# A change to a kernel

A Trainium2 kernel in Tile. Each change is traced through the code before it is run; then its result is given, and at the end why.

## The inputs

From the reference program:

~~~python
D_MODEL = 1024
BATCH = 1
SEQ = 256
DEPTH = 2
N_MEM = 256
N_MIXERS = 2
D_MIX = D_MODEL
ML_HEADS = 4
ML_HEAD_DIM = 192
ML_WIDTH = ML_HEADS * ML_HEAD_DIM
ML_CHUNK = 64
RG_WIDTH = 768
RG_BLOCKS = 8
RG_BLOCK_DIM = RG_WIDTH // RG_BLOCKS
RG_CONV = 4
RG_C = 8.0
XA_HEADS = 4
XA_HEAD_DIM = 64
XA_WIDTH = XA_HEADS * XA_HEAD_DIM
PEER_HEADS = 8
PEER_KEYS = 128
PEER_EXPERTS = PEER_KEYS * PEER_KEYS
PEER_HALF = 128
PEER_QDIM = 2 * PEER_HALF
PEER_TOPK = 16
PEER_TOK_BLOCK = 128
DN_ALPHA = (2 * DEPTH) ** 0.25
DN_BETA = (8 * DEPTH) ** -0.25
LN_EPS = 1e-5
N_A = (DEPTH + 1) // 2
N_B = DEPTH // 2
ML_IN = 4 * ML_WIDTH + 2 * ML_HEADS + XA_WIDTH
RG_IN = 2 * RG_WIDTH + XA_WIDTH
kernel_name = "hybrid_mlstm_rglru_peer_deepnorm"
~~~

The reference program's inputs, by name, type and shape:

~~~text
x: float32 [1, 256, 1024]
mem: float32 [1, 256, 1024]
mlstm_w_in: float32 [1, 1024, 3336]
mlstm_b_gates: float32 [1, 8]
mlstm_norm_g: float32 [1, 768]
rglru_w_in: float32 [1, 1024, 1792]
rglru_conv_w: float32 [1, 4, 768]
rglru_conv_b: float32 [1, 768]
rglru_w_a: float32 [1, 8, 96, 96]
rglru_b_a: float32 [1, 768]
rglru_w_x: float32 [1, 8, 96, 96]
rglru_b_x: float32 [1, 768]
rglru_lam: float32 [1, 768]
xattn_w_kv: float32 [2, 1024, 512]
w_out: float32 [2, 1024, 1024]
ln1_g: float32 [2, 1024]
ln1_b: float32 [2, 1024]
peer_w_q: float32 [2, 1024, 2048]
peer_subkeys: float32 [2, 2, 128, 128]
peer_u: float32 [2, 16384, 1024]
peer_v: float32 [2, 16384, 1024]
ln2_g: float32 [2, 1024]
ln2_b: float32 [2, 1024]
~~~

## The kernel

This version passes the check below. Parts that the changes do not touch are left out, as marked.

~~~python
import math
from contextlib import ExitStack
import concourse.bass as bass
import concourse.tile as tile
from concourse import mybir
F32 = mybir.dt.float32
F32R = mybir.dt.float32r
F16 = mybir.dt.float16
I32 = mybir.dt.int32
U32 = mybir.dt.uint32
AF = mybir.ActivationFunctionType
ALU = mybir.AluOpType
# ... lines 13 to 15 left out
P = 128
D = 1024
T = 256
DT = 8
ALPHA = 4.0 ** 0.25
EPS = 1e-5
GSCALE = 32768.0
N0 = 64
NEG = -1.0e30
SENT = -3.0e38
RAW_BUFS, HL_BUFS = 5, 3
POOL_COLS = 512
HALF_COLS = 384
STEP_US = 2.65
LATE = 4
EXTRA = 3
MIX_COLS = 0
GAP, GAP_R = 56, 8
FILL = (10, 5, 15)
EXTRAS = (EXTRA, 5)
NS = 64
# ... lines 37 to 55 stand in the diff
KMAP = [[(0, 0, ALL)], [(0, 1, LO), (1, 1, HI)], [(1, 0, ALL)], [(2, 0, ALL)], [(2, 1, LO), (3, 1, HI)], [(3, 0, ALL)]]
class Trunk:
    def __init__(self, ctx, tc, A, out):
        self.ctx, self.tc, self.nc, self.A, self.out = ctx, tc, tc.nc, A, out
        pool = lambda name, bufs=1, **k: ctx.enter_context(tc.tile_pool(name=name, bufs=bufs, **k))
        self.const = pool("const")
        self.raw = pool("raw", RAW_BUFS)
        self.hl = pool("hl", HL_BUFS)
        self.small = pool("small", 2)
        self.half_v = pool("half_v", space=DRAM).tile([P, 512], F32, name="half_v")
        self.ps = pool("ps", 8, space=PSUM)
        self.items = []
        self.st = None
# ... lines 69 to 71 left out
        self.kept = {}
        self.loaded, self.split = {}, {}
    def bank(self):
        return self.ps.tile([P, 512], F32, name="bank")
    def copy(self, dst, src, scale=1.0):
        self.flip = not self.flip
        if self.flip:
            self.nc.scalar.activation(dst, src, AF.Copy, scale=scale)
        elif scale == 1.0:
            self.nc.vector.tensor_copy(dst, src)
        else:
            self.nc.vector.tensor_scalar(dst, src, scale, None, op0=ALU.mult)
    def add(self, ap, n, dest=None, keep=None, cuts=1):
        self.items.append((ap, n, dest, keep, [slice(i * n // cuts, (i + 1) * n // cuts) for i in range(cuts)]))
    def pump(self, upto):
        nc = self.nc
        upto = min(upto, len(self.items))
        while self.n_split < upto:
# ... lines 90 to 92 left out
            r = self.loaded.pop(i)
            self.n_split += 1
            if keep is not None:
                self.kept[keep] = r
                continue
            if dest is PLAIN:
                self.split[i] = (r, None)
                continue
            if type(dest) is int:
                h, l = self.extra[dest]
            elif dest is None:
                h = self.hl.tile([P, D], F32R, name="wH")[:, :n]
                l = self.hl.tile([P, D], F32R, name="wL")[:, :n]
            else:
                h, l = dest()
            for c in cuts:
                (nc.vector.tensor_copy if self.cast_dve else nc.scalar.copy)(h[:, c], r[:, c])
# ... lines 110 to 115 left out
            elif k and self.chained:
# ... lines 117 to 120 left out
            elif k:
                nc.gpsimd.tensor_sub(l[:, :k], r[:, :k], h[:, :k].bitcast(F32))
            if k < n:
                rest = lambda l=l, r=r, h=h, c=slice(k, n): nc.vector.tensor_sub(l[:, c], r[:, c], h[:, c].bitcast(F32))
                self.put_off(rest) if self.put_off else rest()
            self.split[i] = (h, l)
            self.n_flight -= getattr(dest, "stage", None) is None
            self.load(len(self.items))
    def load(self, upto):
        while self.n_load < upto:
            ap, n, dest, _, cuts = self.items[self.n_load]
            stage = getattr(dest, "stage", None)
            if stage is None and self.n_flight == RAW_BUFS:
                break
            r = stage() if stage else self.raw.tile([P, D], F32, name="raw")[:, :n]
# ... lines 136 to 139 left out
            self.n_flight += stage is None
# ... lines 141 to 148 left out
    def next(self, ahead=HL_BUFS):
        while callable(self.items[self.n_got][2]) or self.items[self.n_got][3] is not None:
            self.pump(self.n_got + 1)
            self.split.pop(self.n_got, None)
            self.n_got += 1
        i = self.n_got
        if self.ahead:
            next(self.ahead, None)
        self.pump(i + ahead)
        self.n_got += 1
        self.tick()
        return self.split.pop(i)
# ... lines 161 to 173 left out
    def mm3(self, out, sH, sL, mH, mL, start, stop):
        mm = self.nc.tensor.matmul
        mm(out, sH, mH, start=start, stop=False, skip_group_check=True)
        mm(out, sH, mL, start=False, stop=False, skip_group_check=True)
        mm(out, sL, mH, start=False, stop=stop, skip_group_check=True)
# ... lines 179 to 188 left out
    def proj_n(self, splits, stat, order=range(DT), tail=0, extra=EXTRA, hook=(-1, None)):
# ... lines 190 to 192 left out
        late = []
        def products(tt, k, late):
            t = slice(tt * P, (tt + 1) * P)
            w = parts[tt][k]
            c0 = sum(parts[tt][:k])
            for n_, dt_, (h, l) in late:
                self.mm3(banks[tt][k][:, :w], sH[:, dt_, t], sL[:, dt_, t], h[:, c0:c0 + w], l[:, c0:c0 + w],
                         n_ == 0, n_ == last[tt])
        n_ring = DT - 2 - extra
        last = (DT - 1, DT - 1 - n_ring if tail else DT - 1)
        for n, dt in enumerate(order):
# ... lines 204 to 213 left out
            late = []
# ... lines 215 to 222 left out
        for n, part in enumerate(parts0):
# ... lines 224 to 235 left out
        for _ in range(n):
            self.nc.tensor.transpose(b[:, :P], self.ident, self.ident)
    def split_to(self, dH, dL, src, cast=None):
        (cast or self.nc.scalar.copy)(dH, src)
        self.nc.vector.tensor_sub(dL, src, dH.bitcast(F32))
    def fp32(self, out, lhsT, rhs, start=True, stop=True):
        self.nc.tensor.matmul(out, lhsT, rhs, start=start, stop=stop, skip_group_check=True)
    def constants(self):
        nc, A, c = self.nc, self.A, self.const
        self.xHL = c.tile([P, DT, 2 * T], F32R, name="xHL")
        self.xH, self.xL = self.xHL[:, :, :T], self.xHL[:, :, T:]
        self.x = c.tile([P, 2, D], F32, name="x")
        self.cp = c.tile([P, 6, 8], F32, name="cp")
        self.c8 = c.tile([P, 6], F32, name="c8")
        self.n8 = c.tile([P, 6], F32, name="n8")
        tmp = self.tc.tile_pool(name="setup", bufs=1)
# ... lines 252 to 254 left out
        self.ident_r = c.tile([P, P], F32R, name="ident")
        self.ident = self.ident_r.bitcast(F32)
# ... lines 257 to 263 left out
        self.eps = c.tile([P, 1], F32, name="eps")
        nc.vector.memset(self.eps, EPS)
        tmp.__exit__(None, None, None)
    def norm(self, y, last, early, fill=False):
        nc, x = self.nc, self.x
        alpha = ALPHA
        fine = early
        while "b" not in self.kept:
            self.pump(self.n_split + 1)
        g, b = self.kept["g"], self.kept["b"]
        st = self.st = self.st or self.small.tile([P, 2, 4, 6], F32, name="st", bufs=1)
        self.st = None
        mv = self.small.tile([P, 2, 2], F32, name="mv", bufs=1)
        rs = self.small.tile([P, 2], F32, name="rs", bufs=1)
        nm = self.small.tile([P, 2], F32, name="nm", bufs=1)
        Q = 256
        def add(tt, k):
            if fine and tt and k:
                q0, n = 1 + k, 1
            else:
                q0, n = 2 * k, 2
            xs = x[:, tt, q0 * Q:(q0 + n) * Q]
            nc.vector.scalar_tensor_tensor(xs, xs, alpha, y[tt][k][:, :n * Q], op0=ALU.mult, op1=ALU.add)
            return tt, q0, n
        def half(tt, q0, n):
            if fine and tt:
                for q in range(q0, q0 + n):
                    nc.vector.bn_stats(st[:, tt, q, :], x[:, tt, q * Q:(q + 1) * Q])
            else:
                nc.vector.bn_stats(st[:, tt, q0 // 2, :], x[:, tt, q0 * Q:(q0 + 2) * Q])
        def stats(tt):
            n = 4 if fine and tt else 2
            nc.vector.bn_aggr(mv[:, tt, :], st[:, tt, :n].rearrange("p a b -> p (a b)"))
            nc.scalar.activation(rs[:, tt:tt + 1], mv[:, tt, 1:2], AF.Sqrt, bias=self.eps)
        def root(tt):
            nc.vector.reciprocal(rs[:, tt:tt + 1], rs[:, tt:tt + 1])
        def center(tt, q, n):
            qs = slice(q * Q, (q + n) * Q)
            xs = x[:, tt, qs]
            nc.vector.scalar_tensor_tensor(xs, xs, mv[:, tt, 0:1], g[:, qs], op0=ALU.subtract, op1=ALU.mult)
        def spread(tt, q, n):
            qs = slice(q * Q, (q + n) * Q)
            xs = x[:, tt, qs]
            nc.vector.scalar_tensor_tensor(xs, xs, rs[:, tt:tt + 1], b[:, qs], op0=ALU.mult, op1=ALU.add)
        def scale(tt, q, n):
            center(tt, q, n), spread(tt, q, n)
        def scale_beside(q, n):
            xs = x[:, 0, q * Q:(q + n) * Q]
            nc.scalar.activation(xs, xs, AF.Identity, bias=nm[:, 0:1], scale=rs[:, 0:1])
            for p in range(q, q + n):
                qs = slice(p * Q, (p + 1) * Q)
                nc.gpsimd.tensor_mul(x[:, 0, qs], x[:, 0, qs], g[:, qs])
                nc.gpsimd.tensor_add(x[:, 0, qs], x[:, 0, qs], b[:, qs])
        def store(eng, tt, q, n):
            qs = slice(q * Q, (q + n) * Q)
            eng.dma_start(self.out[tt * P:(tt + 1) * P, qs], x[:, tt, qs])
        def turn(tt, q, n, late=None):
            p = self.bank()
            for j in range(2 * n):
                dt = 2 * q + j
                nc.tensor.transpose(p[:, j * P:(j + 1) * P], x[:, tt, dt * P:(dt + 1) * P], self.ident)
            t = slice(tt * P, (tt + 1) * P)
            ds = slice(2 * q, 2 * q + 2 * n)
            src = p[:, :2 * n * P].rearrange("p (a t) -> p a t", a=2 * n)
# ... lines 328 to 366 stand in the diff
        if alone:
            self.pool_cols = D
            self.pump(self.n_got + 3)
        half(*add(0, 0)), half(*add(0, 1)), stats(0)
        root(0)
        nc.vector.tensor_scalar(nm[:, 0:1], mv[:, 0, 0:1], rs[:, 0:1], -1.0, op0=ALU.mult, op1=ALU.mult)
        scale_beside(0, 1 if self.spare else 2)
        if early:
            if self.spare:
                scale(0, 1, 1)
            yield
            part = add(1, 0)
        half(*part)
        owed = []
        if early:
            self.pool_cols = D
            self.pump(self.n_got + 3 + bool(self.spare))
        self.pool_cols, self.put_off = 512 if self.spare else 0, owed.append
# ... lines 385 to 388 left out
        half(*add(1, 1))
        yield
        if alone:
            half(*add(1, 2)), stats(1)
            self.idle(FILL[0])
        if early:
            low = turn(0, 0, 2, True)
        if not alone:
            if early:
                half(*add(1, 2))
            stats(1)
        center(1, 0, 1)
        root(1)
        ps = [self.bank() for _ in range(2)]
        for dt in range(2):
            ds = slice(dt * P, (dt + 1) * P)
            nc.vector.scalar_tensor_tensor(x[:, 1, ds], x[:, 1, ds], rs[:, 1:2], b[:, ds], op0=ALU.mult, op1=ALU.add)
        if self.spare:
            next(self.spare)
        else:
            self.idle(FILL[1])
        for dt in range(2):
            nc.tensor.transpose(ps[dt][:, :P], x[:, 1, dt * P:(dt + 1) * P], self.ident)
            nc.scalar.copy(self.xH[:, dt, P:], ps[dt][:, :P])
        low()
# ... lines 414 to 416 left out
        if spare:
            next(spare)
        else:
            self.idle(FILL[1])
        owed.pop()()
        scale(1, 1, 1)
        def rest():
            yield
            if spare:
                next(spare, None)
            scale(0, 2, 2)
            turn(1, 1, 1)
            yield
            scale(1, 2, 2)
            self.release("g", "b")
            turn(0, 2, 2)
            yield
            turn(1, 2, 2)
            yield
            self.ahead = None
        self.ahead = rest()
    def mem_k(self, kb, dts, at, h, l):
        mH, mL = self.mem
        for n, dt in enumerate(dts):
            for j in range(2):
                o = at(n) + j * P
                self.mm3(kb[:, j * T:(j + 1) * T], h[:, o:o + P], l[:, o:o + P], mH[:, dt, :], mL[:, dt, :],
                         dt == 0 and j == 0, dt == DT - 1)
    def mem_v(self, vb, dts, at, h, l, first=0, last=DT - 1):
        mH, mL = self.mem
        for n, dt in enumerate(dts):
            vs = slice(at(n), at(n) + 256)
            for m in range(2):
                ms = slice(m * P, (m + 1) * P)
                self.mm3(vb[:, m * T:(m + 1) * T], mH[:, dt, ms], mL[:, dt, ms], h[:, vs], l[:, vs],
                         dt == first and m == 0, dt == last)
    def keep_k(self, kb):
        for e in range(2):
            es = slice(e * 64, (e + 1) * 64)
            self.copy(self.kmT[es, e], kb[es, :].rearrange("p (a b) -> p a b", a=2))
    def keep_v(self, vb, part=None):
# ... lines 458 to 471 left out
    def xattn_scores(self, w, xqT):
# ... lines 473 to 477 left out
        for tt in range(2):
# ... lines 479 to 483 left out
        def softmax():
# ... lines 485 to 490 left out
            for tt in range(2):
                for h in range(4):
                    s = banks[2 * tt + h // 2]
                    nc.scalar.activation(self.pr[:, h, tt, :], s[:, (h % 2) * T:(h % 2 + 1) * T], AF.Exp,
                                         bias=mx[:, tt, h:h + 1], scale=0.125, accum_out=sm[:, tt, h:h + 1])
# ... lines 496 to 525 left out
    def mlstm_layer(self):
        nc, tc, A = self.nc, self.tc, self.A
        with ExitStack() as ctx:
# ... lines 529 to 531 left out
            w.tile([P, 80], F32, name="gap")
            self.mixH = w.tile([P, DT, T], F32R, name="mixH")
            self.mixL = w.tile([P, DT, T], F32R, name="mixL")
            self.extra = [(w.tile([P, D], F32R, name=f"eH{i}"), w.tile([P, D], F32R, name=f"eL{i}"))
# ... lines 536 to 658 left out
            self.values1 = [w.tile([P, D], F32R, name=f"vals{z}") for z in "HL"]
# ... lines 660 to 667 left out
            def head_norm():
                st = w.tile([P, 2, 4, 6], F32, name="st0")
                mv = w.tile([P, 2, 4, 2], F32, name="mv0")
# ... lines 671 to 703 left out
            for k in range(2):
                for tt in range(2):
                    ks = slice(k * 384, (k + 1) * 384)
                    nc.scalar.activation(so[:, tt, ks], ob[tt][k][:, :384], AF.Sigmoid)
                    nc.vector.tensor_mul(hn[:, tt, ks], hn[:, tt, ks], so[:, tt, ks])
            def turn():
                for k in range(3):
                    p = self.bank()
                    for j in range(2):
                        for tt in range(2):
                            dt = 2 * k + j
                            nc.tensor.transpose(p[:, (2 * j + tt) * P:(2 * j + tt + 1) * P],
                                                hn[:, tt, dt * P:(dt + 1) * P], self.ident)
                    self.split_to(self.flat2(self.mixH, k), self.flat2(self.mixL, k), p)
            def ahead():
# ... lines 719 to 727 left out
    def rglru_layer(self):
        nc, tc, A = self.nc, self.tc, self.A
        with ExitStack() as ctx:
            bctx = ctx.enter_context(ExitStack())
            w = ctx.enter_context(tc.tile_pool(name="mix1", bufs=1))
            w.tile([P, GAP_R], F32, name="gap")
            self.extra = [(w.tile([P, D], F32R, name=f"eH{i}"), w.tile([P, D], F32R, name=f"eL{i}"))
# ... lines 735 to 737 left out
            cp = self.cp
# ... lines 739 to 744 left out
            for c in range(2):
                h, l = self.next()
                for dt in range(4 * c, 4 * c + 4):
                    for j in range(2):
                        cs = slice(dt % 4 * T + j * P, dt % 4 * T + (j + 1) * P)
# ... lines 750 to 754 left out
            wbH, wbL = [blk.tile([P, 28, P], F32R, name=f"wb{z}") for z in "HL"]
# ... lines 756 to 775 left out
            def conv():
                for i in range(0, 6, 2):
                    for e in range(2):
                        ps = xr[i // 2][:, e * T:(e + 1) * T]
                        nc.scalar.copy(xp[:, i + e, 4:], ps)
                        nc.scalar.activation(xc[:, i + e, :], ps, AF.Identity, bias=cp[:, i + e, 4:5],
                                             scale=cp[:, i + e, 3:4])
# ... lines 783 to 822 left out
            def root(b):
                nc.scalar.activation(fl(th, b), fl(th, b), AF.Sqrt, bias=self.tiny)
# ... lines 825 to 839 left out
            def low(b, tt):
                o = half(b, tt)
                nc.vector.tensor_sub(self.mixL[o], gt[o], self.mixH[o].bitcast(F32))
            def block(co):
                cis = lambda c: [ci for ci in range(6) if any(
                    max(96 * g, P * c) < min(96 * g + 96, P * c + P) and
                    max(96 * g, P * ci) < min(96 * g + 96, P * ci + P) for g in range(8))]
                k = sum(len(cis(c)) for c in range(co))
                b = self.bank()
                for z in range(2):
                    for n, ci in enumerate(cis(co)):
                        m = 2 * (k + n) + z
                        self.mm3(b[:, z * T:(z + 1) * T], wbH[:, m], wbL[:, m], self.mixH[:, ci, :], self.mixL[:, ci, :],
                                 n == 0 and z == 0, n == len(cis(co)) - 1)
                return b
            def gate(co, b):
                for z in range(2):
                    nc.scalar.activation(rr[:, z, co, :], b[:, z * T:(z + 1) * T], AF.Sigmoid,
                                         bias=cp[:, co, 5 + z:6 + z])
# ... lines 859 to 985 left out
    def lists(self, w, ef, gw):
        nc = self.nc
        rs = slice(P - NS, P)
        pk = w.tile([P, GROUPS, 2, NS], F32, name="pk")
        by = lambda a: a.rearrange("p (g s) -> p g s", g=GROUPS)
# ... lines 991 to 998 left out
    def few(self, rows, sums, coefs, acc):
# ... lines 1000 to 1007 left out
        for k in range(2 * NS):
            fetch(k + ring - 1)
            r, n = rows[k % ring], k % NS
            if k == NS:
# ... lines 1012 to 1014 left out
            if k < NS:
                nc.vector.tensor_tensor_reduce(r, r, rep, 1.0, 0.0, ALU.mult, ALU.add, sums[:, n:n + 1])
            elif n == 0:
                nc.vector.tensor_scalar(rep, r, c, None, op0=ALU.mult)
            else:
                nc.vector.scalar_tensor_tensor(acc[0] if n == NS - 1 else rep, r, c, rep, op0=ALU.mult, op1=ALU.add)
            yield
    def deal(self, few, rate):
        self.credit += rate
        if self.credit >= 1.0:
            next(few, None)
            self.credit -= 1.0
    def onehots(self, j):
# ... lines 1028 to 1034 left out
        nc.vector.tensor_tensor(flat(oh[:, 0:2]), two.rearrange("p z (q e t) -> p z q e t", q=2, t=2), pairs(self.gT[:, j]), op=ALU.mult)
        return oh
    def u_step(self):
        g = self.bank()
        h, l = self.next()
        if l is None:
            for dt in range(DT):
                self.fp32(g[:, :N], h[:, dt * P:(dt + 1) * P], self.xF[:, dt], dt == 0, dt == DT - 1)
# ... lines 1043 to 1045 left out
        mm = self.nc.tensor.matmul
        two = lambda a: a.rearrange("p (z t) -> p z t", z=2)
        for dt in range(DT):
            c = slice(dt * P, (dt + 1) * P)
            mm(two(g[:, :2 * N]), h[:, c], two(self.xHL[:, dt, :])[:, :, :N], start=dt == 0, stop=False, skip_group_check=True)
            mm(g[:, :N], l[:, c], self.xH[:, dt, :N], start=False, stop=False, skip_group_check=True)
        return g
    def low(self, g):
        b = self.lows.tile([P, T], F32R, name="low")
        self.nc.scalar.copy(b[:, :N], g[:, N:2 * N])
        return b
    def fold(self, g, b):
        self.nc.tensor.matmul(g[:, :N], self.ident_r, b[:, :N], start=False, stop=True, skip_group_check=True)
    def finish(self, lo, hi, j, g, wp):
        nc = self.nc
        t0 = 4 * j
        lead = g is None
        if not lead:
            self.gated(hi, j, min(t0, N), g)
        if wp is None:
            return
        wv = wp.rearrange("p (t e) -> p e t", t=4)
        ts = slice(t0, t0 + 4)
        n = j if lead else j + 1
        if n < P - N0:
            nc.scalar.activation(hi[:, n:, ts], wv[:, N0 + n:, :], AF.Copy, scale=1.0 / GSCALE)
        nc.vector.scalar_tensor_tensor(lo[:, :, ts], wv[:, :N0, :], 1.0 / GSCALE, lo[:, :, ts],
                                       op0=ALU.mult, op1=ALU.mult)
        nc.vector.scalar_tensor_tensor(hi[:, :n, ts], wv[:, N0:N0 + n, :], 1.0 / GSCALE,
                                       hi[:, :n, ts], op0=ALU.mult, op1=ALU.mult)
    def gated(self, hi, j, t0, g):
        nc = self.nc
        gl = g[:, :N]
        if t0 < N:
            nc.scalar.activation(hi[:, j, t0:], gl[:, t0:], AF.Gelu)
        if t0:
            nc.scalar.activation(gl[:, :t0], gl[:, :t0], AF.Gelu)
            nc.vector.tensor_mul(hi[:, j, :t0], hi[:, j, :t0], gl[:, :t0])
    def peer_layer(self, layer):
        nc, tc, A = self.nc, self.tc, self.A
        self.layer = layer
        with ExitStack() as ctx:
            wg = ctx.enter_context(tc.tile_pool(name=f"wglo{layer}", bufs=1))
            self.i12T = wg.tile([P, T // 4, 2, 4], F16, name="i12T")
            self.gT = wg.tile([P, T // 4, 2, 4], F16, name="gT")
            wg.tile([P, 8], F32, name="gap")
            self.xF = wg.tile([P, DT, N], F32, name="xF")
            self.credit, self.listed = 0.0, False
# ... lines 1094 to 1107 stand in the diff
            self.pool_cols = POOL_COLS
            if layer:
                self.pool_cols = 0
                def on():
                    self.pool_cols = POOL_COLS
                    yield
                self.beside(on())
            with ExitStack() as rctx:
                w = rctx.enter_context(tc.tile_pool(name=f"rt{layer}", bufs=1))
                sk = w.tile([P, 2, P], F32, name="sk")
                nc.scalar.dma_start(sk, A["skT"][layer])
                self.iotac = w.tile([P, 16, 16], F16, name="iotac")
                self.edge = w.tile([P, 8, P], F16, name="edge")
# ... lines 1121 to 1126 left out
                def route():
                    nc.vector.tensor_copy(self.iotac, self.iota2[:, :16, 0:1].to_broadcast([P, 16, 16]))
                    for r, (t0, n) in enumerate(ROWS):
# ... lines 1130 to 1135 left out
                    self.pool_cols = D
# ... lines 1137 to 1147 left out
                    first, n = self.ready, 0
                    for side in (self.keys16(w, 0, ss[0], range(4, 8)), self.routing(w, 0)):
                        for c in side:
                            yield c
                            n += 1
                            if n == LATE:
                                first()
                                self.listed = True
                                yield 2.2
                    for _ in range(LATE):
                        yield STEP_US
                    self.ready()
                def room():
                    dots = DOT * RATES[0] * self.listed
                    if self.items[self.n_split - 1][2] is PLAIN:
                        return 2.6 - dots
                    return 2.3 if self.pool_cols == D else 2.35 - SPLIT - dots
# ... lines 1165 to 1171 left out
                def whole():
                    for _ in range(6):
                        yield
                    nc.vector.tensor_add(self.xF, self.xH[:, :, :N].bitcast(F32), self.xL[:, :, :N].bitcast(F32))
                self.beside(whole())
                self.asked = False
                for gq in range(2):
                    qb = self.proj_t(8, (self.xH, self.xL))
                    for b in range(4):
                        o = 8 * gq + 2 * b
                        nc.scalar.copy(qT[:, o:o + 2, :].rearrange("p a b -> p (a b)"), qb[b])
# ... lines 1183 to 1188 left out
                        self.asked = True
                for k in range(GROUPS):
                    nc.sync.dma_start(self.rep[k * NS:(k + 1) * NS], self.x[P - NS:, 1, :])
                g = []
                for i in range(N0 + 2):
                    if i < N0:
                        g.append(self.u_step())
                        if self.listed:
                            self.deal(few, RATES[0])
                    if 0 < i <= N0 and not plain(i - 1):
                        self.fold(g[i - 1], self.low(g[i - 1]))
                    if i > 1:
                        nc.scalar.activation(lo[:, i - 2, :], g[i - 2][:, :N], AF.Gelu)
                self.finish_sides()
            hi_p = ctx.enter_context(tc.tile_pool(name=f"wghi{layer}", bufs=1))
            hi = hi_p.tile([P, P - N0, N], F32, name="wghi")
            last += [flat(hi, 8), flat(hi, 14)]
            nj = P - N0
            with ExitStack() as octx:
                self.ohp = octx.enter_context(tc.tile_pool(name=f"oh{layer}", bufs=2))
                oh = self.onehots(0)
                def scatter():
                    wp = self.bank()
                    for q in range(4):
                        qs = slice(q * P, (q + 1) * P)
                        for z in (0, 1):
                            nc.tensor.matmul(wp[:, qs], oh[:, 2, q // 2, :, q % 2], oh[:, z, q // 2, :, q % 2], start=z == 0,
                                             stop=z == 1, skip_group_check=True)
                    return wp
                g = []
                for j in range(nj - 1):
                    g.append((self.u_step(), scatter() if j < STEPS else None))
                    if j and not plain(N0 + j - 1):
                        self.fold(g[j - 1][0], self.low(g[j - 1][0]))
                    if j > 1:
                        self.finish(lo, hi, j - 2, *g[j - 2])
                    if j + 1 < STEPS:
                        oh = self.onehots(j + 1)
                    self.deal(few, RATES[1 + (j >= STEPS)])
            cp = ctx.enter_context(tc.tile_pool(name=f"cp{layer}", bufs=HL_BUFS))
# ... lines 1229 to 1262 stand in the diff
                        self.wb = kv.tile([P, 28, P], F32, name="wb")
                        self.mem_dest(kv, m)
                        m.tile([P, 80], F32, name="gap")
                        self.kvw = [(m.tile([P, D], F32R, name=f"kH{c}"), m.tile([P, D], F32R, name=f"kL{c}"))
                                    for c in range(3)]
                        self.part_v = m.tile([P, 512], F32, name="half")
                if i + 2 < P:
                    cs.append(coef(i + 2))
# ... lines 1271 to 1322 stand in the diff
            nc.scalar.dma_start(self.wb, A["rg_blk"])
            kb, self.vb = self.bank(), self.bank()
            def memory():
                for d in (0, 2):
                    yield self.mem_k(kb, (d, d + 1), lambda n: 256 * (d + n), *self.kvw[0])
                for c in (1, 2):
                    yield self.mem_k(kb, (2 * c + 2, 2 * c + 3), KV[0], *self.kvw[c])
# ... lines 1330 to 1336 stand in the diff
        def w(name, n, dts=range(DT)):
            for dt in dts:
                self.add(A[name][dt], n)
        def part(name, dst, k):
            fl = lambda t: t[:, 2 * k:2 * k + 2, :].rearrange("p a b -> p (a b)")
            to = lambda: (fl(dst()[0]), fl(dst()[1]))
            to.pool = True
            self.add(A[name][k], 512, to)
        def first(name):
            w(name, 1024, range(3))
            for k in range(4):
                part("memT", lambda: self.mem, k)
                w(name, 1024, (3 + k,))
            w(name, 1024, (7,))
        def norm(n, layer):
            for k in "gb":
                ap = A[f"{n}_{k}"][layer]
                self.add(bass.AP(tensor=ap.tensor, offset=ap.offset, ap=[[0, P], [1, D]]), D, None, k)
        def tail(layer):
            for i, dt in enumerate(ORDER):
                self.add(A["w_out"][layer, dt], D, i - 2 if 0 <= i - 2 < EXTRAS[layer] else None)
            if layer == 0:
                self.add(A["w1kv"][0], D, lambda: self.values1)
            norm("ln1", layer)
            for g in range(2):
                for dt in range(DT):
                    self.add(A["w_q"][layer, g, dt], D)
# ... lines 1364 to 1370 stand in the diff
                        part("memT", lambda: self.mem, k)
                    else:
                        self.add(A["w1kv"][k - 3], D, lambda c=k - 4: self.kvw[c])
            norm("ln2", layer)
        for dt in range(DT):
            to = lambda dt=dt: (self.xH[:, dt, :], self.xL[:, dt, :])
            if dt > 1:
                to.stage = lambda dt=dt: self.qT[:, dt, :]
            self.add(A["xT"][dt // 2][:, dt % 2 * T:(dt % 2 + 1) * T], T, to)
            self.add(A["w0kg"][dt], 896, cuts=2 if dt < 4 else 1)
        first("w0qx")
        for c in range(4):
            self.add(A["wkv"][c], D)
# ... lines 1384 to 1386 left out
        for c in range(2):
            self.add(A["w1q"][c], D)
# ... lines 1389 to 1391 left out
    def build(self):
        nc = self.nc
        with self.tc.manual_schedule():
# ... lines 1395 to 1397 left out
            with ExitStack() as self.later:
# ... lines 1399 to 1401 left out
def tile_trunk(tc, A, out):
    with ExitStack() as ctx:
        Trunk(ctx, tc, A, out).build()
def layout(inp):
# ... lines 1406 to 1409 left out
    rows = lambda w: w.reshape(DT, P, w.shape[-1])
    o["x"] = c(a["x"][0].reshape(2, P, D).transpose(1, 0, 2))
# ... lines 1412 to 1417 left out
    z = np.zeros((D, 28), w.dtype)
    o["w0kg"] = c(rows(np.concatenate([k, g[:, :4], z, g[:, 4:], z, z, z, np.zeros((D, 8), w.dtype)], axis=1)))
# ... lines 1420 to 1426 left out
    o["w1q"] = c(xq.reshape(2, 4, P, 256).transpose(0, 2, 1, 3).reshape(2, P, D))
# ... lines 1428 to 1432 left out
    for n in ("rglru_w_a", "rglru_w_x"):
# ... lines 1434 to 1436 left out
        full.append(f)
    for co in range(6):
        for ci in range(6):
            if any(max(96 * i, P * co) < min(96 * i + 96, P * co + P) and
                   max(96 * i, P * ci) < min(96 * i + 96, P * ci + P) for i in range(8)):
                for f in full:
                    blk.append(f[P * ci:P * ci + P, P * co:P * co + P])
    o["rg_blk"] = c(np.stack(blk, axis=1))
    kv = a["xattn_w_kv"].reshape(2, 4, 2, P, 512).transpose(0, 1, 3, 2, 4)
    o["wkv"] = c(kv[0].reshape(4, P, D))
    four = kv[1, :2].transpose(1, 0, 2, 3).reshape(P, 4, 2, 256)
    o["w1kv"] = c(np.stack([four[:, :, 1].reshape(P, D), four[:, :, 0].reshape(P, D), *kv[1, 2:].reshape(2, P, D)]))
    o["w_out"] = a["w_out"].reshape(2, DT, P, D)
    o["w_q"] = c(a["peer_w_q"].reshape(2, DT, P, 2, D).transpose(0, 3, 1, 2, 4))
    o["skT"] = c(a["peer_subkeys"].transpose(0, 3, 1, 2))
    o["u_rows"] = c(a["peer_u"].reshape(2, P, P, D).transpose(0, 2, 1, 3))
    o["u"] = c(a["peer_u"].reshape(2, P, P, DT, P).transpose(0, 2, 4, 3, 1).reshape(2, P, P, D))
    o["v"] = c(a["peer_v"].reshape(2, P, P, D).transpose(0, 2, 1, 3))
# ... lines 1455 to 1474 left out
~~~

## The check

Each version is built for the chip and then run in the instruction-level simulator with its race detector on. The run must end, and the outputs must be finite and agree with the reference within bounds. A version can fail by a data race, a semaphore race, a deadlock, NaN or inf, wrong values, a read of memory that it has not written, or a refusal by the build. The simulator fills memory that was never written with NaN and refuses most reads of bytes that still belong to an earlier tile. Tile gives a tile its slot at its first write; tiles of one tag take their slots in the order in which the code first writes them, while other ready work may be reordered; a deadlock over slots is found when the kernel is built.

## Change 1, to the kernel above

~~~diff
--- before.py
+++ after.py
@@ -37,19 +37,25 @@
 N = T - NS
 STEPS = N // 4
 GROUPS = P // NS
-CLOSE, ADD = 104, 110
-RATES = (0.65, 0.85, 0.6, 0.52)
+CLOSES = (104, 114)
+RATES = (0.65, 0.85, 0.6, (0.545, 0.5))
+KEPT, HALVED = (3, 7), (2, 6)
 DOT = 1.28
 SPLIT = 1.25
 ROWS_BUFS = 4
 PLAIN = "plain"
 def plain(i):
     return i < 16 or i < 50 and i % 2 or N0 <= i < N0 + STEPS or i == P - 1
+def extra_of(layer, i):
+    n = KEPT[layer]
+    k = i - (P - 3 * n)
+    return k % n // 2 if layer and k >= 0 and k % n % 2 == 0 else None
 MEM1 = (109, 111, 113, 115, 117, 119, 121)
 KV = (lambda n: 512 * n, lambda n: 512 * n + 256)
 ORDER = (6, 7, 0, 1, 2, 3, 4, 5)
 CAND = [(0, 1, 16, 0), (1, 1, 8, 16), (2, 1, 5, 24), (3, 1, 4, 29), (4, 1, 3, 33), (5, 3, 2, 36), (8, 8, 1, 42)]
 NCAND = 50
+RISE = 104
 ROWS = [(16, 16), (24, 8), (29, 5), (33, 4), (36, 3), (38, 2), (40, 2), (42, 2)]
 TAIL0 = 42
 LO, HI, ALL = slice(0, 64), slice(64, 128), slice(0, 128)
@@ -328,39 +334,68 @@
             nc.scalar.copy(self.xH[:, ds, t], src)
             low = lambda: nc.vector.tensor_sub(self.xL[:, ds, t], src, self.xH[:, ds, t].bitcast(F32))
             return low if late else low()
-        if y is None:
-            for tt in range(2):
-                nc.vector.bn_aggr(mv[:, tt, :], st[:, tt].rearrange("p a b -> p (a b)"))
-            nc.scalar.activation(rs, mv[:, :, 1], AF.Sqrt, bias=self.eps)
-            nc.vector.reciprocal(rs, rs)
-            nc.vector.scalar_tensor_tensor(nm, mv[:, :, 0], -1.0, rs, op0=ALU.mult, op1=ALU.mult)
+        if len(y) == 4:
+            m = N - P
+            half0, half1 = slice(0, 512), slice(512, 1024)
+            def piece(q):
+                xs = x[:, 0, q * Q:(q + 1) * Q]
+                nc.vector.scalar_tensor_tensor(xs, xs, alpha, y[1][:, (q - 2) * Q:(q - 1) * Q], op0=ALU.mult, op1=ALU.add)
+                nc.vector.bn_stats(st[:, 0, q, :], xs)
+            def aggr(tt, n):
+                nc.vector.bn_aggr(mv[:, tt, :], st[:, tt, :n].rearrange("p a b -> p (a b)"))
+                nc.scalar.activation(rs[:, tt:tt + 1], mv[:, tt, 1:2], AF.Sqrt, bias=self.eps)
+            for k in range(2):
+                nc.scalar.copy(self.moved[:m, k], y[2 + k][m:])
+            for k, ks in enumerate((half0, half1)):
+                xs = x[:m, 1, ks]
+                nc.vector.scalar_tensor_tensor(xs, xs, alpha, y[2 + k][:m], op0=ALU.mult, op1=ALU.add)
+                nc.vector.tensor_add(xs, xs, self.moved[:m, k])
+                nc.vector.bn_stats(st[:, 1, k, :], x[:, 1, ks])
+            aggr(1, 2)
+            nc.vector.scalar_tensor_tensor(x[:, 0, half0], x[:, 0, half0], alpha, y[0], op0=ALU.mult, op1=ALU.add)
+            for q in range(2):
+                nc.vector.bn_stats(st[:, 0, q, :], x[:, 0, q * Q:(q + 1) * Q])
+            root(1)
             if last:
-                scale_beside(0, 2)
                 scale(1, 0, 2), store(nc.scalar, 1, 0, 2)
-                scale(0, 2, 2), store(nc.sync, 0, 2, 2)
-                store(nc.sync, 0, 0, 2)
-                center(1, 2, 2)
+                piece(2)
+                scale(1, 2, 2), store(nc.sync, 1, 2, 2)
+                piece(3)
+                aggr(0, 4)
+                root(0)
+                scale(0, 0, 2), store(nc.scalar, 0, 0, 2)
+                center(0, 2, 2)
                 for q in (2, 3):
-                    spread(1, q, 1), store(nc.sync, 1, q, 1)
+                    spread(0, q, 1), store(nc.sync, 0, q, 1)
                 return
-            scale_beside(1, 1)
-            scale(1, 0, 1), scale(0, 0, 1)
+            piece(2)
+            scale(1, 0, 1)
+            piece(3)
+            aggr(0, 4)
             scale(1, 1, 1)
+            root(0)
+            scale(0, 0, 1)
+            next(fill), next(fill)
+            turn(1, 0, 1)
+            next(fill)
             owed = []
             self.put_off = owed.append
             self.pump(self.n_got + 3)
             self.put_off = None
-            next(fill), next(fill), next(fill)
-            turn(0, 0, 1), turn(1, 0, 1)
+            turn(0, 0, 1)
+            scale(0, 1, 1)
             next(fill)
-            turn(0, 1, 1), turn(1, 1, 1)
-            scale(0, 2, 2), scale(1, 2, 2)
+            turn(1, 1, 1), turn(0, 1, 1)
             owed.pop()()
-            next(fill)
-            turn(0, 2, 2)
-            next(fill)
-            turn(1, 2, 2)
+            scale(1, 2, 2), scale(0, 2, 2)
+            next(fill), next(fill)
             self.release("g", "b")
+            def rest():
+                yield
+                turn(1, 2, 2), turn(0, 2, 2)
+                self.ahead = None
+                yield
+            self.ahead = rest()
             yield
             return
         alone = early and not self.spare
@@ -1094,14 +1129,14 @@
             self.lows = ctx.enter_context(tc.tile_pool(name=f"lows{layer}", bufs=1))
             ctx.enter_context(tc.tile_pool(name=f"gap{layer}", bufs=1)).tile([P, 120], F32, name="gap")
             right = ctx.enter_context(ExitStack())
-            lo = right.enter_context(tc.tile_pool(name=f"lo{layer}", bufs=1, side="right")).tile([P, N0, N], F32,
-                                                                                               name="wglo")
             sp = right.enter_context(tc.tile_pool(name=f"few{layer}", bufs=1, side="right"))
             self.rep = sp.tile([P, D], F32, name="rep")
             rows = [sp.tile([P, D], F32, name=f"row{n}") for n in range(ROWS_BUFS)]
             self.lot = sp.tile([P, 2, NS], F32, name="lot")
             sums = sp.tile([P, NS], F32, name="sums")
             coefs = sp.tile([P, NS], F32, name="coefs")
+            lo_p = right.enter_context(ExitStack())
+            lo = lo_p.enter_context(tc.tile_pool(name=f"lo{layer}", bufs=1, side="right")).tile([P, N0, N], F32, name="wglo")
             flat = lambda t, b: t[:, b:b + 6, :].rearrange("p a b -> p (a b)")[:, :D]
             last = []
             few = self.few(rows, sums, coefs, last)
@@ -1229,34 +1264,53 @@
             cp.tile([P, GAP], F32, name="gap", bufs=1)
             kept = HL_BUFS - 1
             block = lambda i: lo[:, i, :] if i < N0 else hi[:, i - N0, :]
+            kept, ccs = KEPT[layer], []
             def coef(i):
-                cc = cp.tile([P, 512], F32R, name="cc")
-                self.split_to(cc[:, :N], cc[:, N:2 * N], block(i))
+                cc = ccs[i - P] if layer and i >= P - kept else cp.tile([P, 512], F32R, name="cc")
+                nc.scalar.copy(cc[:, :N], block(i))
+                nc.scalar.copy(cc[:, 2 * N:3 * N - P], block(i)[:, P:])
+                nc.vector.tensor_sub(cc[:, N:2 * N], block(i), cc[:, :N].bitcast(F32))
                 return cc
             cs = [coef(0), coef(1)]
             g.append((self.u_step(), None))
             self.fold(g[-2][0], self.low(g[-2][0]))
             for j in range(nj - 3, nj):
                 self.finish(lo, hi, j, *g[j])
-            y = [self.bank() for _ in range(DT)]
+            y = [self.bank() for _ in range(4)]
             x, mm = self.x, nc.tensor.matmul
             late = []
-            def products(s, part):
-                c = slice(s * P, (s + 1) * P)
+            def second(part, k, low=False):
+                ks = slice(512 * k, 512 * k + 512)
                 for i_, (h, l), cc in part:
-                    if i_ >= P - kept:
-                        self.mm3(y[s][:, :N], h[:, c], l[:, c], cc[:, :N], cc[:, N:2 * N], False, False)
-                        continue
-                    mm(y[s][:, :2 * N], h[:, c], cc[:, :2 * N], start=i_ == 0, stop=False, skip_group_check=True)
-                    mm(y[s][:, :N], l[:, c], cc[:, :N], start=False, stop=False, skip_group_check=True)
+                    if low:
+                        mm(y[2 + k][:N - P], cc[:, P:N], l[:, ks], start=False, stop=False, skip_group_check=True)
+                    else:
+                        mm(y[2 + k], cc[:, N + P:N + 2 * P], h[:, ks], start=i_ == 0, stop=False, skip_group_check=True)
+            def first(part, c0, n, low=False):
+                k, cs_ = c0 // 512, slice(c0, c0 + n)
+                out = y[k][:, c0 - 512 * k:c0 - 512 * k + n]
+                for i_, (h, l), cc in part:
+                    if low:
+                        mm(out, cc[:, :P], l[:, cs_], start=False, stop=False, skip_group_check=True)
+                    else:
+                        mm(out, cc[:, :P], h[:, cs_], start=i_ == 0, stop=False, skip_group_check=True)
+                        mm(out, cc[:, N:N + P], h[:, cs_], start=False, stop=False, skip_group_check=True)
+            def lead(i):
+                return min(HL_BUFS + max(0, min(kept - HL_BUFS, (i - RISE) // 3)), P - i)
             for i in range(P):
-                late.append((i, self.next(min(HL_BUFS, P - i)), cs.pop(0)))
-                if i + 2 == CLOSE:
+                late.append((i, self.next(lead(i)), cs.pop(0)))
+                if layer and i == N0:
+                    lo_p.close()
+                    t = right.enter_context(tc.tile_pool(name="tail1", bufs=1, side="right"))
+                    self.extra = [[t.tile([P, D], F32R, name=f"v{z}{c}") for z in "HL"] for c in range(kept - HL_BUFS)]
+                    ccs += [t.tile([P, 512], F32R, name=f"cc{c}") for c in range(kept)]
+                    t.tile([P, 8], F32, name="gap")
+                if i + 2 == CLOSES[layer]:
                     for _ in few:
                         pass
                     nc.sync.dma_start(last[1][P - NS:], last[0][:NS])
-                    right.close()
                     if layer == 0:
+                        right.close()
                         kv = self.later.enter_context(tc.tile_pool(name="kv1", bufs=1, side="right"))
                         self.memctx = self.later.enter_context(ExitStack())
                         m = self.memctx.enter_context(tc.tile_pool(name="mem1", bufs=1, side="right"))
@@ -1271,52 +1325,33 @@
                 if layer == 0 and i == MEM1[0]:
                     nc.sync.dma_start(self.part_v, self.half_v)
                 if i > 1:
-                    self.deal(few, RATES[3])
-                if i == ADD:
-                    rs = slice(P - NS, P)
-                    xs = self.x[rs, 1]
-                    nc.vector.scalar_tensor_tensor(xs, xs, ALPHA, last[0][rs], op0=ALU.mult, op1=ALU.add)
-                    nc.vector.tensor_add(xs, xs, last[1][rs])
-                if i + 1 > P - kept:
-                    continue
-                for s in range(DT):
-                    products(s, list(late))
-                late = []
+                    self.deal(few, RATES[3][layer])
+                if 0 <= i - CLOSES[layer] - 2 < 4:
+                    z, k = divmod(i - CLOSES[layer] - 2, 2)
+                    rs, ks = slice(P - NS, P), slice(512 * k, 512 * k + 512)
+                    xs = x[rs, 1, ks]
+                    nc.vector.scalar_tensor_tensor(xs, xs, 1.0 if z else ALPHA, last[z][rs, ks], op0=ALU.mult, op1=ALU.add)
+                if i < P - HALVED[layer]:
+                    second(late[-1:], 0), second(late[-1:], 1)
+                    first(late[-1:], 0, 512)
+                    if i < P - kept:
+                        first(late[-1:], 512, 512)
+                        first(late[-1:], 512, 512, True)
+                    first(late[-1:], 0, 512, True)
+                    second(late[-1:], 0, True), second(late[-1:], 1, True)
+                    if i < P - kept:
+                        late.pop()
             self.pool_cols = MIX_COLS
+            self.moved = hi.rearrange("p a b -> p (a b)")[:, :D].rearrange("p (k c) -> p k c", k=2)
             st = self.st = self.small.tile([P, 2, 4, 6], F32, name="st", bufs=1)
-            turned = [None] * 4
-            def turn(s):
-                q, k = divmod(s, 2)
-                if k == 0:
-                    turned[q] = self.bank()
-                nc.tensor.transpose(turned[q][:, k * P:(k + 1) * P], hi[:, s, :P], self.ident)
-                nc.tensor.transpose(turned[q][:N - P, T + k * P:T + (k + 1) * P], hi[:, s, P:N], self.ident)
-            def onto(q, c0=0, n=T):
-                for tt, m in enumerate((P, N - P)):
-                    xs = x[:m, tt, q * T + c0:q * T + c0 + n]
-                    nc.vector.scalar_tensor_tensor(xs, xs, ALPHA, turned[q][:m, tt * T + c0:tt * T + c0 + n],
-                                                   op0=ALU.mult, op1=ALU.add)
-            def count(q):
-                for tt in range(2):
-                    nc.vector.bn_stats(st[:, tt, q, :], x[:, tt, q * T:(q + 1) * T])
-            for s in range(DT):
-                nc.scalar.copy(self.xHL[:, s, :N], y[s][:, N:2 * N])
-            for s in range(DT):
-                products(s, late)
-                self.fold(y[s], self.xHL[:, s])
-                nc.scalar.copy(hi[:, s, :], y[s][:, :N])
-                if s == 1:
-                    turn(0)
-                elif s == 2:
-                    turn(1), onto(0), count(0)
-                elif s > 2:
-                    turn(s - 1)
-                if s in (4, 6):
-                    onto(s // 2 - 1), count(s // 2 - 1)
-            onto(3, 0, P)
-            turn(DT - 1), onto(3, P, P), count(3)
+            end = late[-HALVED[layer]:]
+            for k in range(2):
+                second(end, k), second(end, k, True)
+            first(end, 0, 512), first(end, 0, 512, True)
+            for c0 in (512, 768):
+                first(late, c0, 256), first(late, c0, 256, True)
             if layer:
-                for _ in self.norm(None, True, False):
+                for _ in self.norm(y, True, False):
                     pass
                 right.close()
                 return
@@ -1330,7 +1365,7 @@
                 self.keep_k(kb)
                 for c in (1, 2):
                     yield self.mem_v(self.vb, (2 * c + 2, 2 * c + 3), KV[1], *self.kvw[c], 4)
-            for _ in self.norm(None, False, False, memory()):
+            for _ in self.norm(y, False, False, memory()):
                 pass
     def plan(self):
         A = self.A
@@ -1364,7 +1399,7 @@
             for i in range(P):
                 self.add(A["u"][layer, i], D, PLAIN if plain(i) else None)
             for i in range(P):
-                self.add(A["v"][layer, i], D)
+                self.add(A["v"][layer, i], D, extra_of(layer, i))
                 if layer == 0 and i in MEM1:
                     k = MEM1.index(i)
                     if k < 4:
~~~

### Trace

1. Hunks in order.
 - Constants: `CLOSES`, per-layer `RATES[3]`, `KEPT`, `HALVED`, `RISE`, `extra_of`.
 - `norm`: the branch `y is None` becomes `len(y) == 4`, reading four PSUM banks and `self.moved`, with part of the turning moved to `self.ahead`.
 - Pools: `few` is opened before `lo`, and `lo` sits in its own `lo_p`.
 - Second half of `peer_layer`: `cc` columns 384:448 are added, `y` shrinks from 8 banks to 4, the operands swap roles (tokens stationary, D moving), `tail1` replaces `lo` in layer 1, and the residual adds are split in four.
 - Tail: transposes and folds are gone, and `norm(y, ...)` is called.
 - Plan: v items get `extra_of(layer, i)`.

2. Shapes of `cc`. N=192, so `cc[:, :N]` is 0:192 (high), `cc[:, N:2*N]` is 192:384 (low), and `cc[:, 2*N:3*N-P]` is 384:448, 64 wide like `block(i)[:, P:]`. `cc[:, N+P:N+2*P]` is 320:448: low of tokens 128..191, then high of the same tokens. All 128 columns are written by the vector subtraction and the second scalar copy. Columns 448:512 are never read. `y[2+k]` rows 0:64 get low·h, rows 64:128 get high·h, and `second(..., True)` adds high·l to rows 0:64. With `moved` added, these are the old three products. `first` gives high·h, low·h and high·l for tokens 0..127. Each output is at most 512 fp32, one bank.

3. Start flags. At i=0, `second(late[-1:], 0)` and `1` start `y[2]` and `y[3]` over all 128 rows; `first(…,0,512)` starts `y[0]`, and `first(…,512,512)` starts `y[1]`. Every other write has start=False. One group per bank is open, so no clear hits another group. Is the missing stop=True harmful? The Trainium skill's PSUM page says `last_mm` behaves as 0x0. The kernel already reads `g[:, N:2*N]` in `low` before the stop of `fold`, with `skip_group_check=True` on the products. Closed.

4. Coverage at the end. Layer 0: i=0..124 do everything and pop; i=125 does tokens 128..191 and columns 0:512 of the first tile and stays; 126 and 127 wait. `end = late[-2:]` is 126,127, and `first(late, 512/768, 256)` covers 125..127. Layer 1: 0..120 full, 121 half, `end` is 122..127, `late` is 121..127. `late[-1:]` at i=121 is 121 itself. Each product occurs once. c0=768 gives `y[1][:, 256:512]`, correct.

5. Ring `hl` and `cc`, layer 0. `lead` is min(3, P-i). At i=125 items 125..127 fill the three slots; 124 has been issued in full. `coef(127)` takes the slot of `cc` 124, also issued. `self.pump(self.n_got + 3)` in `norm` covers g, b and one weight, whose slot is freed by matmuls issued earlier. `owed` receives one entry and is popped once. No cycle.

6. Extras, layer 1. `extra_of` with n=7 and base 107: 107→0, 109→1, 111→2, 113→3, 114→0, 116→1, 118→2, 120→3, 121→0, 123→1, 125→2, 127→3. The rest (104, 105, 106, 108, 110, 112, 115, 117, 119, 122, 124, 126) use `hl`. Held at the end: four extras and three ring slots, exactly 7.
 Is a reuse written before its old reader is issued? Leads: 3 at 104..106, 4 at 107, 5 at 110, 6 at 113, 7 at 116. Item 114 splits at i=110, after 107; 121 at 116, after 114; 123 at 117, after 116; 125 at 119, after 118; 127 at 121, after 120; 120 at 115, after 113.
 Ring: 108 at 106 follows 104; 115 at 111 follows 108; 122 at 116 follows 115; 124 at 118 follows 117; 126 at 120 follows 119. All closed.

7. `tail1`. `lo_p.close()` at i=64 follows `coef(63)`, issued at i=61, and `ccs` is first indexed for 121 at i=119, `self.extra` at about i=105. `ccs[i - P]` runs -7..-1 over seven tiles. Bytes: `lo` was 64·192·4 = 49152; `tail1` is 4·2·4096 + 7·2048 + 32 = 47136. It fits in the freed place, and `lo` is the innermost right-hand pool. In layer 0 `right.close()` closes `lo_p` first, so the order is nested. In layer 1 it comes after `norm`. The pool order alone adds no bytes.

8. `few` and the residual. `last[0]` and `last[1]` lie in `hi` blocks 8..13 and 14..19, experts 72..83. Can the faster 0.545 write `acc[0]` before `coef(77)` at i=75? Of 131 steps (three prefetches and 128 more), at most 40.8+9 come from the scatter phase; finishing by i=75 needs about 41 from the 0.65 phase, or all 64 of 64 steps after `self.listed`, which is set only after half of the routing. The exact moment lies in left-out lines; the old 0.52 was nearly as close. The four adds fall at i=106..109 and 116..119, after the DMA at 102 and 112: z=0 scales by ALPHA and z=1 by 1.0, each half once. Both inputs start at partition 64.

9. `moved`. It is `hi` columns 0:1024, blocks 0..5, whose coefficients were read at i=62..67, and apart from `last`. Scalar reads PSUM rows 64:128 and writes SBUF rows 0:64 before the vector addition; widths are 64×512 on both sides. The vector instructions take at most one PSUM tensor, as the Trainium skill's PSUM page demands. `piece(2)` reads `y[1]` whose other half PE also writes; those writes were issued before it and Tile orders same-bank pairs.

10. Statistics. `aggr(1, 2)` reads `st[:, 1, :2]`, two groups of 512; `aggr(0, 4)` reads four of 256, all written. `root(1)` and `root(0)` precede their `spread`. In the last layer the stores cover tile 1 0:2 and 2:4, tile 0 0:2, 2 and 3. The ordinary `norm` uses `y[tt][k]` with tt in 0,1, so `len(y)` of 4 does not match that form.

11. Fill and deferred turns. `memory()` yields 2+2+2=6; the new branch calls `next(fill)` 2+1+1+2=6, so all `mem_v` work is issued. `rest()` yields at once on the first `self.next()`, and on the second turns dt 4..7. In `rglru_layer`, c=0 reads dt 0..3, which are turned already, and c=1 takes dt 4..7 after its `self.next()`. Both use `x`, `xHL` and `ident` from the constant pool. Lines 735 to 744 are partly left out; the printed lines show no earlier reader.

12. Banks. `y` 4, `kb`, and turns that are freed at once; `vb` is first written after the `y` reads. Live tiles stay within 8, and the old version needed more.

13. Weighing. Every product, slot and reader closes. The riskiest new access is the early overwrite of `self.extra` in layer 1, closed by the leads against the products in step 6; next is the deferred turn of dt 4..7, closed by `h, l = self.next()` at c=1. What remains is the left-out start of the rglru layer and the pace of `few`. The forecast is a pass.

Verdict before the run: it passes the check (chance of passing: 84 in 100).

### Result

The version passed the check.

## Why change 1 passed

A near version deadlocked:

~~~text
DeadlockException: Deadlock detected!
Tile wH_17062 (needed by I-17064, InstTensorCopy from kernel.py::115) is waiting for a slot of tag 'wH' (without tag= or offset=, a tile's tag is its name) of pool 'hl' (bufs=3); all of that tag's slots are held by wH_16950, wH_16989, wH_17029.
If the tiles on a line above must be live at the same time, raise bufs= for their tag or give some of them another tag.
  line 1510, in kernel: with _tile.TileContext(nc) as tc:
~~~

From that version to this one (the hunks that bear on the fault; 9 others are left out):

~~~diff
--- before.py
+++ after.py
@@ -50,5 +50,5 @@
     n = KEPT[layer]
     k = i - (P - 3 * n)
-    return k % n // 2 if k >= 0 and k % n % 2 and k % n < 2 * (n - HL_BUFS) else None
+    return k % n // 2 if layer and k >= 0 and k % n % 2 == 0 else None
 MEM1 = (109, 111, 113, 115, 117, 119, 121)
 KV = (lambda n: 512 * n, lambda n: 512 * n + 256)
~~~

The tightest place is the end of layer 1. `KEPT[1]` is 7, and `first(late, c0, 256)` reads all of items 121..127 after the loop, so all seven must be live at once. `hl` has three slots per tag, so four items must go elsewhere.

With n=7 and k counted from 107, the last seven items have `k % n` 0..6. `return k % n // 2 if layer and k >= 0 and k % n % 2 == 0 else None` sends 0, 2, 4, 6 to four extras and leaves 122, 124, 126 for the ring: 4+3=7.

The near version asked for `k % n % 2` and `k % n < 2 * (n - HL_BUFS)`. That gives only 1, 3, 5, so three extras, and leaves four ring items: 121, 123, 125, 127. The message shows three `wH` tiles held and a fourth waiting. Very likely these are those four, since the count matches, though it names neither items nor layer. The split of 127 waits for 121, whose last reader sits on TensorE behind products of 127: a cycle.

Deciding rule: a tag has `bufs` slots, and a slot frees only after all its readers. The message and the code supply it. The build gives no program, so nothing reaches a chip.

The trace in hindsight. The forecast was right. Step 6 decided it: it listed the destinations of the last items and counted "four extras and three ring slots, exactly 7", the count that the near version breaks. Its leads also recount: 4 at 107, 5 at 110, 6 at 113, 7 at 116. In step 7, 32768 + 14336 + 32 is 47136. Step 8 left open when `self.listed` is set, and step 11 the left-out start of the rglru layer; both rested on lines not printed. The pass settles both doubts for the simulator only.

To carry over. When a change keeps the last n tiles live and divides them between a ring and extra buffers, list the destination of each of those n items and check that the ring's share is no more than its `bufs`, for each n the code uses.
